# A change to a kernel

A Trainium2 kernel in Tile for eight cores. Each change is traced through the code before it is run; then its result is given, and at the end why.

## The inputs

From the reference program:

~~~python
D_MODEL = 1024
BATCH = 1
SEQ = 1024
DEPTH = 1
ATTN_WIDTH = D_MODEL // 2
ATTN_HEAD_DIM = 64
ATTN_QK_DIM = ATTN_HEAD_DIM // 2
ATTN_HEADS = ATTN_WIDTH // ATTN_HEAD_DIM
POOL_WIDTH = D_MODEL // 4
POOL_WINDOWS = (2, 4, 8, 16)
POOL_GROUPS = len(POOL_WINDOWS)
POOL_GROUP_DIM = POOL_WIDTH // POOL_GROUPS
CONV_WIDTH = D_MODEL // 4
CONV_GROUPS = 4
CONV_K = 3
MIX_WIDTH = ATTN_WIDTH + POOL_WIDTH + CONV_WIDTH
IN_WIDTH = 3 * ATTN_WIDTH + POOL_WIDTH + 3 * CONV_WIDTH
D_FF = ((8 * D_MODEL // 3 + 255) // 256) * 256
Q_BLOCK = 128
EPS = 1e-6
kernel_name = "hymba_style_diffattn_pool_shortconv_encoder"
_drawn_inputs = setup_float32
def setup_float32(seed: int = 0) -> dict:
    key = jax.random.key(0)
    ks = jax.random.split(key, 20)
    f32 = jnp.float32
    n = lambda k, shape, s: jax.random.normal(k, shape, f32) * s
    return {
        "x": n(ks[0], (BATCH, SEQ, D_MODEL), 1.0),
        "c": n(ks[1], (BATCH, D_MODEL), 1.0),
        "w_ada": n(ks[2], (DEPTH, D_MODEL, 6 * D_MODEL), D_MODEL ** -0.5),
        "b_ada": n(ks[3], (DEPTH, 6 * D_MODEL), 0.02),
        "g_mix": 1.0 + n(ks[4], (DEPTH, D_MODEL), 0.1),
        "w_in": n(ks[5], (DEPTH, D_MODEL, IN_WIDTH), D_MODEL ** -0.5),
        "lambda_q1": n(ks[6], (DEPTH, ATTN_QK_DIM), 0.1),
        "lambda_k1": n(ks[7], (DEPTH, ATTN_QK_DIM), 0.1),
        "lambda_q2": n(ks[8], (DEPTH, ATTN_QK_DIM), 0.1),
        "lambda_k2": n(ks[9], (DEPTH, ATTN_QK_DIM), 0.1),
        "g_subln": 1.0 + n(ks[10], (DEPTH, ATTN_WIDTH), 0.1),
        "w_pool": n(ks[11], (DEPTH, POOL_GROUPS, POOL_GROUP_DIM, POOL_GROUP_DIM), POOL_GROUP_DIM ** -0.5),
        "pool_scale": 1.0 + n(ks[12], (DEPTH, POOL_WIDTH), 0.1),
        "conv_w": n(ks[13], (DEPTH, CONV_K, CONV_WIDTH), 0.5),
        "w_out": n(ks[14], (DEPTH, MIX_WIDTH, D_MODEL), MIX_WIDTH ** -0.5),
        "g_ffn": 1.0 + n(ks[15], (DEPTH, D_MODEL), 0.1),
        "w_gate_up": n(ks[16], (DEPTH, D_MODEL, 2 * D_FF), D_MODEL ** -0.5),
        "w_down": n(ks[17], (DEPTH, D_FF, D_MODEL), D_FF ** -0.5),
        "g_final": 1.0 + n(ks[18], (D_MODEL,), 0.1),
    }
def setup_float32(seed=0):
    import zlib
    import numpy as np
    out = dict(_drawn_inputs(seed))
    spreads = {}
    factors = {'lambda_q1': 8.0, 'lambda_k1': 8.0, 'lambda_q2': 6.15, 'lambda_k2': 8.0}
    for name, (base, spread) in spreads.items():
        noise = np.random.default_rng([zlib.crc32(name.encode()), seed]).standard_normal(out[name].shape)
        drawn = base * np.exp(spread * noise) if base else spread * noise
        out[name] = __import__('jax').numpy.asarray(drawn.astype(out[name].dtype))
    for name, factor in factors.items():
        out[name] = (out[name] * factor).astype(out[name].dtype)
    return out
def setup_inputs():
    return {k: jnp.asarray(v).astype(jnp.bfloat16) for k, v in setup_float32(0).items()}
~~~

## The kernel

This version passes the check below.

~~~python
import contextlib
import numpy as np
import ml_dtypes
from concourse import bass, mybir
BF = mybir.dt.bfloat16
F32 = mybir.dt.float32
AF = mybir.ActivationFunctionType
ALU = mybir.AluOpType
AX = mybir.AxisListType
ds = bass.ds
EPS = 1e-6
LAMBDA_INIT = 0.2
QSCALE = 32 ** -0.5
GROUPS = [list(range(8))]
A8 = ("core_a", "core_b", "hbm")
def input_shard_spec():
    return {
        "x": (None, A8, None),
        "c": (None, A8),
        "w_ada": (None, A8, None),
        "g_subln": (None, A8),
    }
def _tables():
    bf = ml_dtypes.bfloat16
    pos = np.arange(1024)
    blk, r = (pos // 128) * 128.0, (pos % 128) * 1.0
    one = np.ones(1024)
    aug = np.zeros((8, 5, 3, 1024))
    ct = np.zeros((8, 128, 2, 128))
    edge = np.zeros((8, 128, 258))
    sel = np.zeros((128, 2, 128))
    for p in range(128):
        for h in range(2):
            sel[p, h, (p % 64) + 64 * h] = 1.0
    for h in range(8):
        s = 2.0 ** (-(h + 1))
        aug[h, :, 0] = [0 * one, -s * blk, -s * r, one, one]
        aug[h, :, 1] = [one, one, one, s * blk, s * r]
        aug[h, :, 2] = [one, -one, -one, -s * blk, -s * r]
        k = np.arange(128)[:, None]
        q = np.arange(128)[None, :]
        ck = -2.0 * s * np.maximum(0, k - q)
        for p in range(128):
            for hh in range(2):
                ct[h, p, hh] = ck[(p % 64) + 64 * hh]
        edge[h, :, 0] = float(h > 0)
        edge[h, :, 1] = float(h < 7)
        t = h * 128 + np.arange(128)
        for g, w in enumerate((2, 4, 8, 16)):
            lo = np.clip(t - w // 2, 0, 1024)
            hi = np.clip(t + w - w // 2, 0, 1024)
            b = 64 * (g % 2)
            edge[h, b:b + 64, 2 + 128 * (g // 2):130 + 128 * (g // 2)] = 1.0 / (hi - lo)
    return dict(
        aug=aug.astype(bf), ct=ct.astype(bf), sel=sel.astype(bf),
        ident=np.eye(128).astype(bf), edge=edge.astype(np.float32),
    )
def kernel(tc, ins, outs):
    with contextlib.ExitStack() as es:
        _body(tc, ins, outs, es)
def _body(tc, ins, outs, es):
    nc = tc.nc
    T = {k: nc.inline_tensor(v, name="tab_" + k) for k, v in _tables().items()}
    x, w_in, w_ada = ins["x"][0], ins["w_in"][0], ins["w_ada"][0]
    w_out, w_gu, w_dn = ins["w_out"][0], ins["w_gate_up"][0], ins["w_down"][0]
    out = outs[0][0]
    PE, ACT, DVE, POOL, SP = nc.tensor, nc.scalar, nc.vector, nc.gpsimd, nc.sync
    SYNC = mybir.DependencyInfo(mybir.DependencyClass.Sync, mybir.DependencyReason.DATA)
    per = es.enter_context(tc.sbuf_pool(name="per", bufs=1))
    wk = es.enter_context(tc.sbuf_pool(name="wk", bufs=2))
    wts = es.enter_context(tc.sbuf_pool(name="wts", bufs=1))
    early = contextlib.ExitStack()
    ea = early.enter_context(tc.sbuf_pool(name="ea", bufs=1))
    mid = es.enter_context(tc.sbuf_pool(name="mid", bufs=1, side="right"))
    wpo = es.enter_context(tc.sbuf_pool(name="wpo", bufs=1, side="right"))
    attn = contextlib.ExitStack()
    at_ = attn.enter_context(tc.sbuf_pool(name="at_", bufs=1, side="right"))
    es.enter_context(tc.manual_schedule())
    ACT.preload_act_table_set("natural_log_exp_and_others")
    xo = per.tile([128, 1024], BF, name="xo")
    SP.dma_start(out=xo[:], in_=x)
    crow = per.tile([1, 128], BF, name="crow")
    SP.dma_start(out=crow[:], in_=ins["c"][:, :])
    ident = per.tile([128, 128], BF, name="ident")
    SP.dma_start(out=ident[:], in_=T["ident"][:, :])
    wa = ea.tile([128, 48, 128], BF, name="wa")
    adav = w_ada.rearrange("p (m c) -> p m c", c=128)
    SP.dma_start(out=wa[:, 0:16, :], in_=adav[:, 0:16, :])
    pid = SP.partition_id()
    pid_g = POOL.partition_id()
    wr = ea.tile([128, 8, 192], BF, name="wr")
    for s in range(3):
        SP.dma_start(out=wr[:, :, s * 64:(s + 1) * 64],
                     in_=w_in[:, ds(pid * 64 + s * 512, 64)].rearrange("(j p) c -> p j c", p=128))
    sm = per.tile([72, 128], BF, name="sm")
    for (o, n, src) in ((0, 48, ins["b_ada"][0]), (48, 8, ins["g_mix"][0]), (56, 8, ins["g_ffn"][0]),
                        (64, 6, ins["conv_w"][0].rearrange("k c -> (k c)")), (70, 2, ins["pool_scale"][0])):
        ACT.dma_start(out=sm[o:o + n, :], in_=src.rearrange("(a p) -> a p", p=128))
    QK = at_.tile([128, 3, 1024], BF, name="QK")
    for p in range(2):
        SP.dma_start(out=QK[64 * p + 32:64 * p + 37], in_=T["aug"][ds(pid, 1)].rearrange("o a b c -> (o a) b c"))
    CT = at_.tile([128, 2, 128], BF, name="CT")
    SP.dma_start(out=CT[:], in_=T["ct"][ds(pid, 1)].rearrange("o a b c -> (o a) b c"))
    SEL = at_.tile([128, 2, 128], BF, name="SEL")
    SP.dma_start(out=SEL[:], in_=T["sel"][:, :, :])
    lv = per.tile([128, 4, 32], BF, name="lv")
    for i, nm in enumerate(("lambda_q1", "lambda_k1", "lambda_q2", "lambda_k2")):
        SP.dma_start(out=lv[:, i, :], in_=ins[nm][0].partition_broadcast(128))
    gb = per.tile([128, 64], BF, name="gb")
    SP.dma_start(out=gb[:], in_=ins["g_subln"][0].partition_broadcast(128))
    edge = mid.tile([128, 258], F32, name="edge")
    SP.dma_start(out=edge[:], in_=T["edge"][ds(pid, 1)].rearrange("o a b -> (o a) b"))
    wbd = mid.tile([128, 2, 128], BF, name="wbd")
    POOL.memset(wbd[:], 0.0)
    for g in range(4):
        b = 64 * (g % 2)
        SP.dma_start(out=wbd[b:b + 64, g // 2, b:b + 64], in_=ins["w_pool"][0, g])
    bulk, issued = [], []
    wpc = wpo.tile([128, 8, 1024], BF, name="wpc", offset=0)
    wo = wpo.tile([128, 8, 1024], BF, name="wo", offset=16384)
    NT = [(i * 512, 512) for i in range(5)] + [(2560, 256)]
    NF = len(NT)
    gsrc = w_gu.rearrange("(j p) c -> p j c", p=128)
    wg, wd = {}, {}
    for h in range(2):
        bulk.append(lambda h=h: SP.dma_start(out=wa[:, 16 + 16 * h:32 + 16 * h, :], in_=adav[:, 16 + 16 * h:32 + 16 * h, :]))
    for h in range(2):
        bulk.append(lambda h=h: SP.dma_start(out=wpc[:, 4 * h:4 * h + 4, :], in_=w_in[512 * h:512 * h + 512, 1536:2560].rearrange("(j p) c -> p j c", p=128)))
    for h in range(2):
        bulk.append(lambda h=h: SP.dma_start(out=wo[:, 4 * h:4 * h + 4, :], in_=w_out[512 * h:512 * h + 512, :].rearrange("(j p) c -> p j c", p=128)))
    def q_gu(pool, i):
        def go(b, h):
            o, n = NT[i]
            if i not in wg:
                wg[i] = pool().tile([128, 2, 8, n], BF, name=f"wg{i}")
            return SP.dma_start(out=wg[i][:, b, 4 * h:4 * h + 4], in_=gsrc[:, 4 * h:4 * h + 4, 2816 * b + o:2816 * b + o + n])
        for b in range(2):
            for h in range(2):
                bulk.append(lambda b=b, h=h: go(b, h))
    def q_dn(i):
        def go(h):
            o, n = NT[i]
            nj = n // 128
            if i not in wd:
                wd[i] = (pools["late1"].tile([128, nj, 1024], BF, name=f"wd{i}") if i < 4 else
                         wpo.tile([128, nj, 1024], BF, name=f"wd{i}", offset=20480 + 8192 * (i - 4)))
            s = slice(h * nj // 2, (h + 1) * nj // 2)
            return SP.dma_start(out=wd[i][:, s], in_=w_dn[o + s.start * 128:o + s.stop * 128, :].rearrange("(j p) c -> p j c", p=128))
        for h in range(2):
            bulk.append(lambda h=h: go(h))
    pools = {}
    for i in range(NF):
        q_gu((lambda: wts) if i < 4 else (lambda: pools["late2"]) if i == 4 else (lambda: pools["late1"]), i)
        if i > 0:
            q_dn(i - 1)
    q_dn(NF - 1)
    gfb = per.tile([128, 1024], BF, name="gfb")
    bulk.append(lambda: SP.dma_start(out=gfb[:], in_=ins["g_final"][:].partition_broadcast(128)))
    def pump(n, after=None):
        for _ in range(min(n, len(bulk))):
            d = bulk.pop(0)()
            if len(issued) >= 2:
                tc.add_manual_dep(d.ins, issued[-2].ins.name, SYNC, reason="pace")
            if after is not None:
                tc.add_manual_dep(d.ins, after.ins.name, SYNC, reason="gate")
                after = None
            issued.append(d)
    eps = per.tile([128, 1], F32, name="eps")
    DVE.memset(eps[:], EPS)
    one11 = per.tile([1, 1], BF, name="one11")
    DVE.memset(one11[:], 1.0)
    vaug = at_.tile([128, 8, 2, 65], BF, name="vaug")
    DVE.memset(vaug[:, :, :, 64:65], 1.0)
    G = ea.tile([128, 2, 10, 512], BF, name="G")
    for e in (0, 9):
        POOL.memset(G[:, :, e, :], 0.0)
    def rsqrt(dst, ss, n, tag):
        ln = wk.tile([128, dst.shape[1]], F32, name="ln", tag="ln" + tag)
        ACT.activation(out=ln[:], in_=ss, func=AF.Ln, bias=eps[:], scale=1.0 / n)
        return ACT.activation(out=dst, in_=ln[:], func=AF.Exp, scale=-0.5)
    xoT = per.tile([128, 8, 128], BF, name="xoT")
    madA = ea.tile([128, 8, 16], F32, name="madA")
    madB = per.tile([128, 8, 32], F32, name="madB")
    mpA = per.tile([128, 16], F32, name="mpA")
    mpB = per.tile([128, 32], F32, name="mpB")
    smT = per.tile([128, 72], F32, name="smT")
    modsA = per.tile([128, 16], F32, name="modsA")
    modsB = per.tile([128, 32], F32, name="modsB")
    A1 = per.tile([128, 8], F32, name="A1")
    A2 = per.tile([128, 8], F32, name="A2")
    sh1b = per.tile([128, 8], BF, name="sh1b")
    psA_ = contextlib.ExitStack()
    psA = psA_.enter_context(tc.psum_pool(name="psA", bufs=1, reuse_waits="tile"))
    pst = psA.tile([128, 512], F32, name="pst")
    tp = psA.tile([128, 8, 128], BF, name="tp")
    smp = psA.tile([128, 72], BF, name="smp")
    pq = [psA.tile([128, 512], F32, name=f"pq{h}") for h in range(2)]
    pvb = psA.tile([128, 64], F32, name="pvb")
    pv = psA.tile([128, 8, 64], F32, name="pv")
    PE.matmul(pst[:, 0:1], lhsT=crow[:], rhs=one11[:], start=True, stop=True)
    ce = per.tile([128, 1], F32, name="ce")
    cact = per.tile([128, 1], BF, name="cact")
    ss = per.tile([128, 2], F32, name="ss")
    junk = wk.tile([128, 1024], BF, name="junk", bufs=1)
    ACT.activation(out=junk[:, 0:512], in_=xo[:, 0:512], func=AF.Square, accum_out=ss[:, 0:1])
    DVE.scalar_tensor_tensor(out=junk[:, 512:1024], in0=xo[:, 512:1024], scalar=1.0, in1=xo[:, 512:1024],
                             op0=ALU.mult, op1=ALU.mult, accum_out=ss[:, 1:2])
    sst = per.tile([128, 1], F32, name="sst")
    DVE.tensor_tensor(out=sst[:], in0=ss[:, 0:1], in1=ss[:, 1:2], op=ALU.add)
    rs = per.tile([128, 1], F32, name="rs")
    rsqrt(rs[:], sst[:], 1024, "x")
    ACT.activation(out=ce[:], in_=pst[:, 0:1], func=AF.Exp, scale=-1.0)
    xs = wk.tile([128, 1024], BF, name="xs", bufs=1)
    for h in range(2):
        DVE.tensor_scalar(out=xs[:, h * 512:(h + 1) * 512], in0=xo[:, h * 512:(h + 1) * 512], scalar1=rs[:], scalar2=None, op0=ALU.mult)
    DVE.tensor_scalar(out=ce[:], in0=ce[:], scalar1=1.0, scalar2=None, op0=ALU.add)
    DVE.reciprocal(out=ce[:], in_=ce[:])
    DVE.tensor_tensor(out=cact[:], in0=pst[:, 0:1], in1=ce[:], op=ALU.mult)
    for j in range(8):
        PE.transpose(out=tp[:, j, :], in_=xs[:, j * 128:(j + 1) * 128], identity=ident[:])
    for m in range(16):
        PE.matmul(pst[:, 16 + m:17 + m], lhsT=wa[:, m, :], rhs=cact[:], start=True, stop=True)
    PE.transpose(out=smp[:], in_=sm[:], identity=ident[0:72, 0:72])
    DVE.tensor_copy(out=xoT[:, 0:4, :], in_=tp[:, 0:4, :])
    ACT.copy(out=xoT[:, 4:8, :], in_=tp[:, 4:8, :])
    DVE.tensor_copy(out=mpA[:], in_=pst[:, 16:32])
    ACT.copy(out=smT[:], in_=smp[:])
    with tc.collective(replica_groups=GROUPS, shared_outs=[madA[:], G[:, 0, 1:9, :], G[:, 1, 1:9, :]], sems=3) as cc:
        s0, s1, s2 = cc.sems
        pat = "R p f -> S p R f"
        i1 = cc.remote_dma_broadcast_einops(G[:, 0, 1:9, :], xoT[:, 0:4, :].rearrange("p a b -> p (a b)"), remote_sem=s1, repeat=pat)
        i0 = cc.remote_dma_broadcast_einops(madA[:], mpA[:], remote_sem=s0, repeat=pat)
        i2 = cc.remote_dma_broadcast_einops(G[:, 1, 1:9, :], xoT[:, 4:8, :].rearrange("p a b -> p (a b)"), remote_sem=s2, repeat=pat)
        cc.wait_inc(s0, i0, acquire=[madA[:]])
        cc.wait_inc(s1, i1, acquire=[G[:, 0, 1:9, :]])
        cc.wait_inc(s2, i2, acquire=[G[:, 1, 1:9, :]])
    DVE.tensor_reduce(out=modsA[:], in_=madA[:].rearrange("p r m -> p m r"), axis=AX.X, op=ALU.add)
    DVE.tensor_tensor(out=modsA[:], in0=modsA[:], in1=smT[:, 0:16], op=ALU.add)
    DVE.scalar_tensor_tensor(out=A1[:], in0=modsA[:, 8:16], scalar=1.0, in1=smT[:, 48:56], op0=ALU.add, op1=ALU.mult)
    DVE.tensor_copy(out=sh1b[:], in_=modsA[:, 0:8])
    ws = ea.tile([128, 8, 192], BF, name="ws")
    for j in range(8):
        DVE.tensor_scalar(out=ws[:, j, :], in0=wr[:, j, :], scalar1=A1[:, j:j + 1], scalar2=None, op0=ALU.mult)
    shr = ea.tile([128, 8, 128], BF, name="shr")
    DVE.tensor_copy(out=shr[:], in_=sh1b[:].unsqueeze(2).to_broadcast([128, 8, 128]))
    for j in range(8):
        PE.matmul(pst[:, 64:65], lhsT=wr[:, j, 0:128], rhs=sh1b[:, j:j + 1], start=(j == 0), stop=(j == 7))
    for j in range(8):
        PE.matmul(pvb[:], lhsT=shr[:, j, :], rhs=wr[:, j, 128:192], start=(j == 0), stop=(j == 7))
    qkb = per.tile([128, 1], F32, name="qkb")
    qkbs = per.tile([128, 1], F32, name="qkbs")
    vb = per.tile([128, 64], F32, name="vb")
    DVE.tensor_copy(out=qkb[:], in_=pst[:, 64:65])
    DVE.tensor_scalar(out=qkbs[:], in0=qkb[:], scalar1=QSCALE, scalar2=None, op0=ALU.mult)
    DVE.tensor_copy(out=vb[:], in_=pvb[:])
    lp = per.tile([128, 2, 32], F32, name="lp")
    ls = per.tile([128, 2], F32, name="ls")
    neglam = per.tile([128, 1], F32, name="neglam")
    gbs = per.tile([128, 64], F32, name="gbs")
    lv2 = lv[:].rearrange("p (a b) f -> p a b f", b=2)
    DVE.tensor_tensor(out=lp[:], in0=lv2[:, :, 0, :], in1=lv2[:, :, 1, :], op=ALU.mult)
    DVE.tensor_reduce(out=ls[:], in_=lp[:], axis=AX.X, op=ALU.add)
    ACT.activation(out=ls[:], in_=ls[:], func=AF.Exp)
    DVE.scalar_tensor_tensor(out=neglam[:], in0=ls[:, 1:2], scalar=-LAMBDA_INIT, in1=ls[:, 0:1],
                             op0=ALU.add, op1=ALU.subtract)
    DVE.tensor_scalar(out=gbs[:], in0=gb[:], scalar1=1.0 - LAMBDA_INIT, scalar2=None, op0=ALU.mult)
    Gv = G[:].rearrange("p a r (j c) -> p a r j c", c=128)
    def qk(j0, j1, h):
        for j in range(j0, j1):
            last = PE.matmul(pq[h][:], lhsT=ws[:, j, 0:128], rhs=Gv[:, j // 4, 1 + 4 * h:5 + 4 * h, j % 4, :],
                             start=(j == 0), stop=(j == 7), skip_group_check=True)
        return last
    qk(0, 4, 1)
    qk(0, 4, 0)
    gate = qk(4, 8, 1)
    qk(4, 8, 0)
    pump(7, after=gate)
    for h in (1, 0):
        sl = slice(h * 512, (h + 1) * 512)
        for p in range(2):
            q0, k0 = 32 * p, 64 + 32 * p
            ACT.activation(out=QK[64 * p:64 * p + 32, 0, sl], in_=pq[h][q0:q0 + 32, :], func=AF.Identity,
                           bias=qkbs[q0:q0 + 32, :], scale=QSCALE)
            DVE.tensor_scalar(out=QK[64 * p:64 * p + 32, 1, sl], in0=pq[h][k0:k0 + 32, :],
                              scalar1=qkb[k0:k0 + 32, :], scalar2=None, op0=ALU.add)
            POOL.tensor_copy(out=QK[64 * p:64 * p + 32, 2, sl], in_=QK[64 * p:64 * p + 32, 1, sl])
    def vproj(i0, i1):
        for i in range(i0, i1):
            for j in range(8):
                PE.matmul(pv[:, i, :], lhsT=Gv[:, j // 4, 1 + i, j % 4, :], rhs=ws[:, j, 128:192],
                          start=(j == 0), stop=(j == 7))
    vproj(0, 8)
    hown = mid.tile([128, 8, 144], BF, name="hown")
    for a in range(2):
        js = slice(4 * a, 4 * a + 4)
        POOL.tensor_scalar(out=hown[:, js, 0:8], in0=Gv[:, a, ds(pid_g, 1), :, 120:128].rearrange("p o j c -> p (o j) c"),
                           scalar1=1.0, scalar2=None, op0=ALU.mult)
        POOL.tensor_scalar(out=hown[:, js, 136:144], in0=Gv[:, a, ds(pid_g + 2, 1), :, 0:8].rearrange("p o j c -> p (o j) c"),
                           scalar1=1.0, scalar2=None, op0=ALU.mult)
    POOL.tensor_copy(out=hown[:, :, 8:136], in_=xoT[:])
    for j in range(8):
        POOL.tensor_scalar(out=hown[:, j, :], in0=hown[:, j, :], scalar1=A1[:, j:j + 1], scalar2=modsA[:, j:j + 1],
                           op0=ALU.mult, op1=ALU.add)
    POOL.tensor_scalar(out=hown[:, :, 0:8], in0=hown[:, :, 0:8], scalar1=edge[:, 0:1], scalar2=None, op0=ALU.mult)
    POOL.tensor_scalar(out=hown[:, :, 136:144], in0=hown[:, :, 136:144], scalar1=edge[:, 1:2], scalar2=None, op0=ALU.mult)
    asend = per.tile([128, 8, 64], BF, name="asend")
    arecv = per.tile([128, 8, 64], BF, name="arecv")
    mixT = per.tile([128, 8, 128], BF, name="mixT")
    gt1b = per.tile([128, 1024], BF, name="gt1b")
    gt2b = per.tile([128, 1024], BF, name="gt2b")
    AT = at_.tile([128, 8, 64], F32, name="AT")
    asq = per.tile([128, 8], F32, name="asq")
    ars = per.tile([128, 8], F32, name="ars")
    mT = per.tile([32, 128], BF, name="mT")
    up = mid.tile([128, 2, 144], F32, name="up")
    xc = mid.tile([128, 2, 144], F32, name="xc")
    cc_ = mid.tile([128, 2, 144], F32, name="cc_")
    bg = mid.tile([128, 2, 144], F32, name="bg")
    yc = mid.tile([128, 2, 128], F32, name="yc")
    psA_.close()
    psB_ = contextlib.ExitStack()
    psB = psB_.enter_context(tc.psum_pool(name="psB", bufs=1, reuse_waits="tile"))
    Stiles = {}
    red = {}
    PT = {}
    def S(t, p, h):
        qt = 7 - t
        if (t, p, h) not in Stiles:
            Stiles[t, p, h] = psB.tile([128, 512], F32, name="S", bufs=3)
        s = Stiles[t, p, h]
        r0 = 64 * p
        R = slice(r0, r0 + 37)
        qs = slice(qt * 128, (qt + 1) * 128)
        a, b = h * 512, (h + 1) * 512
        d0, d1 = qt * 128, (qt + 1) * 128
        if a < d0:
            e = min(b, d0)
            PE.matmul(s[:, 0:e - a], lhsT=QK[R, 0, qs], rhs=QK[R, 1, a:e], start=True, stop=True)
        if b > d1:
            z = max(a, d1)
            PE.matmul(s[:, z - a:512], lhsT=QK[R, 0, qs], rhs=QK[R, 2, z:b], start=True, stop=True)
        if a <= d0 < b:
            PE.matmul(s[:, d0 - a:d1 - a], lhsT=QK[R, 0, qs], rhs=QK[R, 1, d0:d1], start=True, stop=False)
            for hh in range(2):
                PE.matmul(s[:, d0 - a:d1 - a], lhsT=CT[r0:r0 + 64, hh, :], rhs=SEL[r0:r0 + 64, hh, :],
                          start=False, stop=(hh == 1))
    def mx(t, p, h):
        if t not in red:
            red[t] = wk.tile([128, 2, 2], F32, name="red")
        DVE.tensor_reduce(out=red[t][:, p, h:h + 1], in_=Stiles.pop((t, p, h))[:], axis=AX.X, op=ALU.max)
    nms = {}
    def nmax(t):
        nms[t] = wk.tile([128, 2], BF, name="nm")
        DVE.tensor_reduce(out=nms[t][:], in_=red.pop(t)[:], axis=AX.X, op=ALU.max, negate=True)
    OB = {}
    def ob():
        if not OB:
            OB[0] = psB.tile([128, 512], F32, name="OB")
        return OB[0]
    def mr(t):
        qt = 7 - t
        for p in range(2):
            r = 64 * p + 32
            PE.matmul(ob()[r:r + 1, 384:512], lhsT=nms[t][:, p:p + 1], rhs=ident[:], start=True, stop=True)
        nms.pop(t)
    def mrc(t):
        qt = 7 - t
        for p in range(2):
            r = 64 * p + 32
            ACT.copy(out=QK[r:r + 1, 0, qt * 128:(qt + 1) * 128], in_=ob()[r:r + 1, 384:512])
    ST = {}
    def st(t, g):
        qt = 7 - t
        for p in range(2):
            ST[t, g, p] = psB.tile([128, 4, 128], F32, name="ST", bufs=3)
        qs = slice(qt * 128, (qt + 1) * 128)
        for ki in range(4):
            kt = 4 * g + ki
            ks = slice(kt * 128, (kt + 1) * 128)
            for p in range(2):
                r0 = 64 * p
                R = slice(r0, r0 + 37)
                PE.matmul(ST[t, g, p][:, ki, :], lhsT=QK[R, 2 if kt > qt else 1, ks], rhs=QK[R, 0, qs],
                          start=True, stop=(kt != qt))
                if kt == qt:
                    for hh in range(2):
                        PE.matmul(ST[t, g, p][:, ki, :], lhsT=SEL[r0:r0 + 64, hh, :], rhs=CT[r0:r0 + 64, hh, :],
                                  start=False, stop=(hh == 1))
    def ex(t, g):
        if t not in PT:
            PT[t] = at_.tile([128, 2, 8, 128], BF, name="PT", bufs=2)
        for p in range(2):
            ACT.activation(out=PT[t][:, p, 4 * g:4 * g + 4, :], in_=ST.pop((t, g, p))[:], func=AF.Exp)
    def pvm(t):
        o = 192 * (t % 2)
        for p in range(2):
            for kt in range(8):
                PE.matmul(ob()[:, o + 65 * p:o + 65 * p + 65], lhsT=PT[t][:, p, kt, :], rhs=vaug[:, kt, p, :],
                          start=(kt == 0), stop=(kt == 7))
        PT.pop(t)
    def comb(t):
        o = 192 * (t % 2)
        O = ob()[:, o:o + 130].rearrange("q (p c) -> q p c", p=2)
        rc = wk.tile([128, 2], F32, name="rc")
        DVE.reciprocal(out=rc[:], in_=O[:, :, 64])
        tt = wk.tile([128, 64], F32, name="tt")
        DVE.tensor_scalar(out=tt[:], in0=O[:, 0, 0:64], scalar1=rc[:, 0:1], scalar2=None, op0=ALU.mult)
        DVE.scalar_tensor_tensor(out=AT[:, t, :], in0=O[:, 1, 0:64], scalar=rc[:, 1:2], in1=tt[:], op0=ALU.mult, op1=ALU.add)
        jk = wk.tile([128, 64], F32, name="jk")
        DVE.scalar_tensor_tensor(out=jk[:], in0=AT[:, t, :], scalar=1.0, in1=AT[:, t, :], op0=ALU.mult, op1=ALU.mult,
                                 accum_out=asq[:, t:t + 1])
    def subln(t0, t1):
        rsqrt(ars[:, t0:t1], asq[:, t0:t1], 64, "a")
        for t in range(t0, t1):
            DVE.scalar_tensor_tensor(out=asend[:, 7 - t, :], in0=AT[:, t, :], scalar=ars[:, t:t + 1],
                                     in1=gbs[:], op0=ALU.mult, op1=ALU.mult)
    def misc(dt=F32, n=512):
        return psB.tile([128, n], dt, name="misc")
    def f_ada():
        pt = misc()
        for m in range(32):
            PE.matmul(pt[:, m:m + 1], lhsT=wa[:, 16 + m, :], rhs=cact[:], start=True, stop=True)
        ACT.copy(out=mpB[:], in_=pt[:, 0:32])
        with tc.collective(replica_groups=GROUPS, shared_outs=[madB[:]], sems=1) as cc:
            inc = cc.remote_dma_broadcast_einops(madB[:], mpB[:], remote_sem=cc.sems[0], repeat="R p f -> S p R f")
            cc.wait_inc(cc.sems[0], inc, acquire=[madB[:]])
    def f_mods():
        DVE.tensor_reduce(out=modsB[:], in_=madB[:].rearrange("p r m -> p m r"), axis=AX.X, op=ALU.add)
        DVE.tensor_tensor(out=modsB[:], in0=modsB[:], in1=smT[:, 16:48], op=ALU.add)
        DVE.scalar_tensor_tensor(out=A2[:], in0=modsB[:, 16:24], scalar=1.0, in1=smT[:, 56:64], op0=ALU.add, op1=ALU.mult)
        mb = wk.tile([128, 32], BF, name="mb")
        DVE.tensor_copy(out=mb[:], in_=modsB[:])
        pt = misc(BF, 128)
        PE.transpose(out=pt[0:32, :], in_=mb[:], identity=ident[:])
        ACT.copy(out=mT[:], in_=pt[0:32, :])
    def f_row(m0, dst, h):
        pt = misc()
        for jj in range(4):
            m = m0 + 4 * h + jj
            PE.matmul(pt[:, jj * 128:(jj + 1) * 128], lhsT=ident[0:32, m:m + 1].to_broadcast([32, 128]), rhs=mT[:],
                      start=True, stop=True)
        ACT.copy(out=dst[:, h * 512:(h + 1) * 512], in_=pt[:])
    def f_pc(m, dst):
        pt = misc()
        for j in range(8):
            PE.matmul(pt[:, 0:144], lhsT=wpc[:, j, m * 128:(m + 1) * 128], rhs=hown[:, j, :], start=(j == 0), stop=(j == 7))
        ACT.copy(out=dst, in_=pt[:, 0:144])
    s2t = mid.tile([128, 2, 143], F32, name="s2t")
    s4t = mid.tile([128, 2, 141], F32, name="s4t")
    s8t = mid.tile([128, 137], F32, name="s8t")
    s16t = mid.tile([128, 129], F32, name="s16t")
    dT = mid.tile([128, 2, 128], BF, name="dT")
    def f_pool():
        POOL.tensor_tensor(out=s2t[:], in0=up[:, :, 0:143], in1=up[:, :, 1:144], op=ALU.add)
        POOL.tensor_tensor(out=s4t[:], in0=s2t[:, :, 0:141], in1=s2t[:, :, 2:143], op=ALU.add)
        POOL.tensor_tensor(out=s8t[:], in0=s4t[:, 1, 0:137], in1=s4t[:, 1, 4:141], op=ALU.add)
        POOL.tensor_tensor(out=s16t[:], in0=s8t[:, 0:129], in1=s8t[:, 8:137], op=ALU.add)
        tot = [s2t[0:64, 0, 7:135], s4t[64:128, 0, 6:134], s8t[0:64, 4:132], s16t[64:128, 0:128]]
        for g in range(4):
            P = slice(64 * (g % 2), 64 * (g % 2) + 64)
            m_ = wk.tile([128, 128], F32, name="m_")
            c0 = 2 + 128 * (g // 2)
            POOL.tensor_tensor(out=m_[P, :], in0=tot[g], in1=edge[P, c0:c0 + 128], op=ALU.mult)
            POOL.tensor_tensor(out=dT[P, g // 2, :], in0=m_[P, :], in1=up[P, g // 2, 8:136], op=ALU.subtract)
    def f_conv(t):
        u = wk.tile([128, 144], F32, name="u")
        POOL.tensor_tensor(out=u[:], in0=cc_[:, t, :], in1=xc[:, t, :], op=ALU.mult)
        tm = wk.tile([128, 128], F32, name="tm")
        POOL.tensor_scalar(out=yc[:, t, :], in0=u[:, 7:135], scalar1=smT[:, 64 + t:65 + t], scalar2=None, op0=ALU.mult)
        for k in (1, 2):
            POOL.tensor_scalar(out=tm[:], in0=u[:, 7 + k:135 + k], scalar1=smT[:, 64 + 2 * k + t:65 + 2 * k + t], scalar2=None, op0=ALU.mult)
            POOL.tensor_tensor(out=yc[:, t, :], in0=yc[:, t, :], in1=tm[:], op=ALU.add)
        POOL.tensor_tensor(out=mixT[:, 6 + t, :], in0=yc[:, t, :], in1=bg[:, t, 8:136], op=ALU.mult)
    def f_wbd():
        pt = misc()
        for t in range(2):
            PE.matmul(pt[:, t * 128:(t + 1) * 128], lhsT=wbd[:, t, :], rhs=dT[:, t, :], start=True, stop=True)
        for t in range(2):
            ACT.activation(out=mixT[:, 4 + t, :], in_=pt[:, t * 128:(t + 1) * 128], func=AF.Copy, scale=smT[:, 70 + t:71 + t])
    fill = {
        0: [f_ada],
        1: [lambda: f_pc(0, up[:, 0, :]), lambda: f_pc(1, up[:, 1, :])],
        2: [lambda: f_pc(6, xc[:, 0, :]), lambda: f_pc(4, cc_[:, 0, :]), f_pool],
        3: [lambda: f_pc(2, bg[:, 0, :]), lambda: f_pc(7, xc[:, 1, :]), lambda: f_conv(0)],
        4: [lambda: f_pc(5, cc_[:, 1, :]), lambda: f_pc(3, bg[:, 1, :]), lambda: f_conv(1)],
        5: [f_mods, f_wbd],
        6: [lambda: f_row(0, gt1b, 0), lambda: f_row(0, gt1b, 1)],
        7: [lambda: f_row(24, gt2b, 0), lambda: f_row(24, gt2b, 1)],
    }
    blocks = ((0, 1), (1, 1), (0, 0), (1, 0))
    for (p, h) in blocks[0:2]:
        S(0, p, h)
    DVE.tensor_tensor(out=vaug[:, :, 0, 0:64], in0=pv[:], in1=vb[:].unsqueeze(1).to_broadcast([128, 8, 64]), op=ALU.add)
    DVE.tensor_scalar(out=vaug[:, :, 1, 0:64], in0=vaug[:, :, 0, 0:64], scalar1=neglam[:], scalar2=None, op0=ALU.mult)
    for (p, h) in blocks[0:2]:
        mx(0, p, h)
    for (p, h) in blocks[2:4]:
        S(0, p, h)
        mx(0, p, h)
    nmax(0)
    for (p, h) in blocks[0:2]:
        S(1, p, h)
    mr(0)
    mrc(0)
    early_closed = False
    for t in range(8):
        st(t, 0)
        if t < 7:
            S(t + 1, *blocks[2])
            mx(t + 1, *blocks[0])
        ex(t, 0)
        if t > 0:
            pvm(t - 1)
            comb(t - 1)
        st(t, 1)
        if t < 7:
            S(t + 1, *blocks[3])
            for b in blocks[1:4]:
                mx(t + 1, *b)
            nmax(t + 1)
        ex(t, 1)
        if t == 4:
            subln(0, 4)
        if t < 6:
            for b in blocks[0:2]:
                S(t + 2, *b)
        for f in fill[t]:
            f()
        if t == 1:
            early.close()
            pools["late1"] = es.enter_context(tc.sbuf_pool(name="late1", bufs=1, reuse_waits="tile"))
        if t == 1:
            pump(18)
        if t < 7:
            mr(t + 1)
            mrc(t + 1)
    pvm(7)
    comb(7)
    subln(4, 8)
    psB_.close()
    attn.close()
    pools["late2"] = es.enter_context(tc.sbuf_pool(name="late2", bufs=1, side="right", reuse_waits="tile"))
    with tc.collective(replica_groups=GROUPS, shared_outs=[arecv[:]], sems=1) as cc:
        inc = cc.remote_dma_broadcast_einops(arecv[:], asend[:], remote_sem=cc.sems[0], rearrange="R p S f -> S p R f")
        cc.wait_inc(cc.sems[0], inc, acquire=[arecv[:]])
    h2T = xoT
    x1 = per.tile([128, 1024], F32, name="x1")
    psC_ = contextlib.ExitStack()
    psC = psC_.enter_context(tc.psum_pool(name="psC", bufs=1, reuse_waits="tile"))
    py = [psC.tile([128, 512], F32, name=f"py{h}") for h in range(2)]
    pa = psC.tile([128, 4, 128], BF, name="pa")
    for h in range(2):
        for n, j in enumerate((4, 5, 6, 7)):
            PE.matmul(py[h][:], lhsT=mixT[:, j, :], rhs=wo[:, j, h * 512:(h + 1) * 512], start=(n == 0), stop=False,
                      skip_group_check=True)
    av = arecv[:].rearrange("p r f -> p (r f)")
    for j in range(4):
        gate = PE.transpose(out=pa[:, j, :], in_=av[:, j * 128:(j + 1) * 128], identity=ident[:])
    pump(100, after=gate)
    DVE.tensor_copy(out=mixT[:, 0:4, :], in_=pa[:])
    s1v = per.tile([128, 2], F32, name="s1v")
    for h in range(2):
        sl = slice(h * 512, (h + 1) * 512)
        for j in range(4):
            PE.matmul(py[h][:], lhsT=mixT[:, j, :], rhs=wo[:, j, sl], start=False, stop=(j == 3), skip_group_check=True)
        DVE.tensor_tensor(out=x1[:, sl], in0=py[h][:], in1=gt1b[:, sl], op=ALU.mult)
        DVE.tensor_tensor(out=x1[:, sl], in0=x1[:, sl], in1=xo[:, sl], op=ALU.add)
        jk2 = wk.tile([128, 1024], BF, name="junk", bufs=1)
        ACT.activation(out=jk2[:, 0:512], in_=x1[:, sl], func=AF.Square, accum_out=s1v[:, h:h + 1])
    s1t = per.tile([128, 1], F32, name="s1t")
    r1 = per.tile([128, 1], F32, name="r1")
    DVE.tensor_tensor(out=s1t[:], in0=s1v[:, 0:1], in1=s1v[:, 1:2], op=ALU.add)
    rsqrt(r1[:], s1t[:], 1024, "1")
    xs = wk.tile([128, 1024], BF, name="xs", bufs=1)
    pa2 = psC.tile([128, 8, 128], BF, name="pa2")
    for h in range(2):
        DVE.tensor_scalar(out=xs[:, h * 512:(h + 1) * 512], in0=x1[:, h * 512:(h + 1) * 512], scalar1=r1[:], scalar2=None, op0=ALU.mult)
    for j in range(8):
        PE.transpose(out=pa2[:, j, :], in_=xs[:, j * 128:(j + 1) * 128], identity=ident[:])
        if j % 2 == 0:
            DVE.tensor_scalar(out=h2T[:, j, :], in0=pa2[:, j, :], scalar1=A2[:, j:j + 1], scalar2=modsB[:, 8 + j:9 + j],
                              op0=ALU.mult, op1=ALU.add)
        else:
            ACT.activation(out=h2T[:, j, :], in_=pa2[:, j, :], func=AF.Identity, scale=A2[:, j:j + 1],
                           bias=modsB[:, 8 + j:9 + j])
    ACT.preload_act_table_set("silu_and_others")
    psC_.close()
    psD = es.enter_context(tc.psum_pool(name="psD", bufs=1, reuse_waits="tile"))
    pgu = [[psD.tile([128, 4, 128], F32, name=f"pgu{b}{i}") for b in range(2)] for i in range(2)]
    pd = [psD.tile([128, 512], F32, name=f"pd{h}") for h in range(2)]
    aT = {}
    def gateup(i):
        o, n = NT[i]
        nj = n // 128
        t = pgu[i % 2]
        for b in range(2):
            for f in range(nj):
                for j in range(8):
                    PE.matmul(t[b][:, f, :], lhsT=wg[i][:, b, j, f * 128:(f + 1) * 128], rhs=h2T[:, j, :],
                              start=(j == 0), stop=(j == 7))
        sg = wk.tile([128, 4, 128], F32, name="sg")
        ACT.activation(out=sg[:, 0:nj], in_=t[0][:, 0:nj], func=AF.Silu)
        aT[i] = wk.tile([128, 4, 128], BF, name="aT")
        DVE.tensor_tensor(out=aT[i][:, 0:nj], in0=t[1][:, 0:nj], in1=sg[:, 0:nj], op=ALU.mult)
    def down(i, h):
        nj = NT[i][1] // 128
        for j in range(nj):
            PE.matmul(pd[h][:], lhsT=aT[i][:, j, :], rhs=wd[i][:, j, h * 512:(h + 1) * 512],
                      start=(i == 0 and j == 0), stop=(i == NF - 1 and j == nj - 1), skip_group_check=True)
    for i in range(NF):
        gateup(i)
        if 0 < i < NF - 1:
            for h in range(2):
                down(i - 1, h)
    ACT.preload_act_table_set("natural_log_exp_and_others")
    x2 = wpo.tile([128, 1024], F32, name="x2", offset=16384)
    s2v = per.tile([128, 2], F32, name="s2v")
    for h in range(2):
        down(NF - 2, h)
        down(NF - 1, h)
        sl = slice(h * 512, (h + 1) * 512)
        DVE.tensor_tensor(out=x2[:, sl], in0=pd[h][:], in1=gt2b[:, sl], op=ALU.mult)
        DVE.tensor_tensor(out=x2[:, sl], in0=x2[:, sl], in1=x1[:, sl], op=ALU.add)
        jk2 = wk.tile([128, 1024], BF, name="junk", bufs=1)
        ACT.activation(out=jk2[:, 0:512], in_=x2[:, sl], func=AF.Square, accum_out=s2v[:, h:h + 1])
    s2s = per.tile([128, 1], F32, name="s2s")
    r2 = per.tile([128, 1], F32, name="r2")
    DVE.tensor_tensor(out=s2s[:], in0=s2v[:, 0:1], in1=s2v[:, 1:2], op=ALU.add)
    rsqrt(r2[:], s2s[:], 1024, "1")
    osb = wk.tile([128, 1024], BF, name="xs", bufs=1)
    for h in range(2):
        sl = slice(h * 512, (h + 1) * 512)
        os_ = osb[:, sl]
        ev = wpo.tile([128, 8, 512], BF, name=f"ev{h}", offset=8192 * h)
        DVE.scalar_tensor_tensor(out=os_, in0=x2[:, sl], scalar=r2[:], in1=gfb[:, sl], op0=ALU.mult, op1=ALU.mult)
        with tc.collective(replica_groups=GROUPS, shared_outs=[ev[:]], sems=1) as cc:
            inc = cc.remote_dma_broadcast_einops(ev[:], os_, remote_sem=cc.sems[0], repeat="R p f -> S p R f")
            cc.wait_inc(cc.sems[0], inc, acquire=[ev[:]])
        SP.dma_start(out=out[:, sl].rearrange("(r p) f -> p r f", p=128), in_=ev[:])
~~~

## The check

Each version is built for the chip and then run in the instruction-level simulator with its race detector on. The run must end, and the outputs must be finite and agree with the reference within bounds. A version can fail by a data race, a semaphore race, a deadlock, NaN or inf, wrong values, a read of memory that it has not written, or a refusal by the build. The simulator fills memory that was never written with NaN and refuses most reads of bytes that still belong to an earlier tile. Tile gives a tile its slot at its first write; tiles of one tag take their slots in the order in which the code first writes them, while other ready work may be reordered; a deadlock over slots is found when the kernel is built.

## Change 1, to the kernel above

~~~diff
--- before.py
+++ after.py
@@ -98,6 +98,8 @@
         ACT.dma_start(out=sm[o:o + n, :], in_=src.rearrange("(a p) -> a p", p=128))
     QK = at_.tile([128, 3, 1024], BF, name="QK")
     for p in range(2):
+        DVE.memset(QK[64 * p + 32:64 * p + 64], 0.0)
+    for p in range(2):
         SP.dma_start(out=QK[64 * p + 32:64 * p + 37], in_=T["aug"][ds(pid, 1)].rearrange("o a b c -> (o a) b c"))
     CT = at_.tile([128, 2, 128], BF, name="CT")
     SP.dma_start(out=CT[:], in_=T["ct"][ds(pid, 1)].rearrange("o a b c -> (o a) b c"))
@@ -159,8 +161,8 @@
     def pump(n, after=None):
         for _ in range(min(n, len(bulk))):
             d = bulk.pop(0)()
-            if len(issued) >= 2:
-                tc.add_manual_dep(d.ins, issued[-2].ins.name, SYNC, reason="pace")
+            if len(issued) >= 3:
+                tc.add_manual_dep(d.ins, issued[-3].ins.name, SYNC, reason="pace")
             if after is not None:
                 tc.add_manual_dep(d.ins, after.ins.name, SYNC, reason="gate")
                 after = None
@@ -197,6 +199,12 @@
     pq = [psA.tile([128, 512], F32, name=f"pq{h}") for h in range(2)]
     pvb = psA.tile([128, 64], F32, name="pvb")
     pv = psA.tile([128, 8, 64], F32, name="pv")
+    wz = per.tile([128, 512], BF, name="wz")
+    DVE.memset(wz[:], 0.0)
+    def warm(pt, n):
+        for _ in range(n):
+            PE.matmul(pt[:], lhsT=wz[:, 0:128], rhs=wz[:], start=True, stop=True)
+    dmy = psA.tile([128, 512], F32, name="dmy")
     PE.matmul(pst[:, 0:1], lhsT=crow[:], rhs=one11[:], start=True, stop=True)
     ce = per.tile([128, 1], F32, name="ce")
     cact = per.tile([128, 1], BF, name="cact")
@@ -216,11 +224,13 @@
     DVE.tensor_scalar(out=ce[:], in0=ce[:], scalar1=1.0, scalar2=None, op0=ALU.add)
     DVE.reciprocal(out=ce[:], in_=ce[:])
     DVE.tensor_tensor(out=cact[:], in0=pst[:, 0:1], in1=ce[:], op=ALU.mult)
+    warm(dmy, 8)
     for j in range(8):
         PE.transpose(out=tp[:, j, :], in_=xs[:, j * 128:(j + 1) * 128], identity=ident[:])
     for m in range(16):
         PE.matmul(pst[:, 16 + m:17 + m], lhsT=wa[:, m, :], rhs=cact[:], start=True, stop=True)
     PE.transpose(out=smp[:], in_=sm[:], identity=ident[0:72, 0:72])
+    warm(dmy, 10)
     DVE.tensor_copy(out=xoT[:, 0:4, :], in_=tp[:, 0:4, :])
     ACT.copy(out=xoT[:, 4:8, :], in_=tp[:, 4:8, :])
     DVE.tensor_copy(out=mpA[:], in_=pst[:, 16:32])
@@ -228,8 +238,8 @@
     with tc.collective(replica_groups=GROUPS, shared_outs=[madA[:], G[:, 0, 1:9, :], G[:, 1, 1:9, :]], sems=3) as cc:
         s0, s1, s2 = cc.sems
         pat = "R p f -> S p R f"
+        i0 = cc.remote_dma_broadcast_einops(madA[:], mpA[:], remote_sem=s0, repeat=pat)
         i1 = cc.remote_dma_broadcast_einops(G[:, 0, 1:9, :], xoT[:, 0:4, :].rearrange("p a b -> p (a b)"), remote_sem=s1, repeat=pat)
-        i0 = cc.remote_dma_broadcast_einops(madA[:], mpA[:], remote_sem=s0, repeat=pat)
         i2 = cc.remote_dma_broadcast_einops(G[:, 1, 1:9, :], xoT[:, 4:8, :].rearrange("p a b -> p (a b)"), remote_sem=s2, repeat=pat)
         cc.wait_inc(s0, i0, acquire=[madA[:]])
         cc.wait_inc(s1, i1, acquire=[G[:, 0, 1:9, :]])
@@ -240,13 +250,14 @@
     DVE.tensor_copy(out=sh1b[:], in_=modsA[:, 0:8])
     ws = ea.tile([128, 8, 192], BF, name="ws")
     for j in range(8):
-        DVE.tensor_scalar(out=ws[:, j, :], in0=wr[:, j, :], scalar1=A1[:, j:j + 1], scalar2=None, op0=ALU.mult)
-    shr = ea.tile([128, 8, 128], BF, name="shr")
-    DVE.tensor_copy(out=shr[:], in_=sh1b[:].unsqueeze(2).to_broadcast([128, 8, 128]))
+        if j % 5 < 3:
+            DVE.tensor_scalar(out=ws[:, j, :], in0=wr[:, j, :], scalar1=A1[:, j:j + 1], scalar2=None, op0=ALU.mult)
+        else:
+            ACT.activation(out=ws[:, j, :], in_=wr[:, j, :], func=AF.Copy, scale=A1[:, j:j + 1])
     for j in range(8):
         PE.matmul(pst[:, 64:65], lhsT=wr[:, j, 0:128], rhs=sh1b[:, j:j + 1], start=(j == 0), stop=(j == 7))
     for j in range(8):
-        PE.matmul(pvb[:], lhsT=shr[:, j, :], rhs=wr[:, j, 128:192], start=(j == 0), stop=(j == 7))
+        PE.matmul(pvb[:], lhsT=sh1b[:, j:j + 1].to_broadcast([128, 128]), rhs=wr[:, j, 128:192], start=(j == 0), stop=(j == 7))
     qkb = per.tile([128, 1], F32, name="qkb")
     qkbs = per.tile([128, 1], F32, name="qkbs")
     vb = per.tile([128, 64], F32, name="vb")
@@ -279,10 +290,19 @@
         sl = slice(h * 512, (h + 1) * 512)
         for p in range(2):
             q0, k0 = 32 * p, 64 + 32 * p
-            ACT.activation(out=QK[64 * p:64 * p + 32, 0, sl], in_=pq[h][q0:q0 + 32, :], func=AF.Identity,
-                           bias=qkbs[q0:q0 + 32, :], scale=QSCALE)
-            DVE.tensor_scalar(out=QK[64 * p:64 * p + 32, 1, sl], in0=pq[h][k0:k0 + 32, :],
-                              scalar1=qkb[k0:k0 + 32, :], scalar2=None, op0=ALU.add)
+            if h == 1:
+                ACT.activation(out=QK[64 * p:64 * p + 32, 1, sl], in_=pq[h][k0:k0 + 32, :], func=AF.Identity,
+                               bias=qkb[k0:k0 + 32, :])
+                ACT.activation(out=QK[64 * p:64 * p + 32, 0, sl], in_=pq[h][q0:q0 + 32, :], func=AF.Identity,
+                               bias=qkbs[q0:q0 + 32, :], scale=QSCALE)
+            else:
+                DVE.tensor_scalar(out=QK[64 * p:64 * p + 32, 1, sl], in0=pq[h][k0:k0 + 32, :],
+                                  scalar1=qkb[k0:k0 + 32, :], scalar2=None, op0=ALU.add)
+        for p in range(2):
+            q0 = 32 * p
+            if h == 0:
+                DVE.tensor_scalar(out=QK[64 * p:64 * p + 32, 0, sl], in0=pq[h][q0:q0 + 32, :],
+                                  scalar1=QSCALE, scalar2=qkbs[q0:q0 + 32, :], op0=ALU.mult, op1=ALU.add)
             POOL.tensor_copy(out=QK[64 * p:64 * p + 32, 2, sl], in_=QK[64 * p:64 * p + 32, 1, sl])
     def vproj(i0, i1):
         for i in range(i0, i1):
@@ -329,7 +349,7 @@
             Stiles[t, p, h] = psB.tile([128, 512], F32, name="S", bufs=3)
         s = Stiles[t, p, h]
         r0 = 64 * p
-        R = slice(r0, r0 + 37)
+        R = slice(r0, r0 + 64)
         qs = slice(qt * 128, (qt + 1) * 128)
         a, b = h * 512, (h + 1) * 512
         d0, d1 = qt * 128, (qt + 1) * 128
@@ -379,7 +399,7 @@
             ks = slice(kt * 128, (kt + 1) * 128)
             for p in range(2):
                 r0 = 64 * p
-                R = slice(r0, r0 + 37)
+                R = slice(r0, r0 + 64)
                 PE.matmul(ST[t, g, p][:, ki, :], lhsT=QK[R, 2 if kt > qt else 1, ks], rhs=QK[R, 0, qs],
                           start=True, stop=(kt != qt))
                 if kt == qt:
@@ -403,12 +423,16 @@
         O = ob()[:, o:o + 130].rearrange("q (p c) -> q p c", p=2)
         rc = wk.tile([128, 2], F32, name="rc")
         DVE.reciprocal(out=rc[:], in_=O[:, :, 64])
+        yield
         tt = wk.tile([128, 64], F32, name="tt")
         DVE.tensor_scalar(out=tt[:], in0=O[:, 0, 0:64], scalar1=rc[:, 0:1], scalar2=None, op0=ALU.mult)
+        yield
         DVE.scalar_tensor_tensor(out=AT[:, t, :], in0=O[:, 1, 0:64], scalar=rc[:, 1:2], in1=tt[:], op0=ALU.mult, op1=ALU.add)
+        yield
         jk = wk.tile([128, 64], F32, name="jk")
         DVE.scalar_tensor_tensor(out=jk[:], in0=AT[:, t, :], scalar=1.0, in1=AT[:, t, :], op0=ALU.mult, op1=ALU.mult,
                                  accum_out=asq[:, t:t + 1])
+        yield
     def subln(t0, t1):
         rsqrt(ars[:, t0:t1], asq[:, t0:t1], 64, "a")
         for t in range(t0, t1):
@@ -488,55 +512,62 @@
         7: [lambda: f_row(24, gt2b, 0), lambda: f_row(24, gt2b, 1)],
     }
     blocks = ((0, 1), (1, 1), (0, 0), (1, 0))
-    for (p, h) in blocks[0:2]:
-        S(0, p, h)
+    for b in blocks[0:2]:
+        S(0, *b)
+    for b in blocks[0:2]:
+        mx(0, *b)
+    for b in blocks[2:4]:
+        S(0, *b)
+        mx(0, *b)
+    nmax(0)
     DVE.tensor_tensor(out=vaug[:, :, 0, 0:64], in0=pv[:], in1=vb[:].unsqueeze(1).to_broadcast([128, 8, 64]), op=ALU.add)
-    DVE.tensor_scalar(out=vaug[:, :, 1, 0:64], in0=vaug[:, :, 0, 0:64], scalar1=neglam[:], scalar2=None, op0=ALU.mult)
-    for (p, h) in blocks[0:2]:
-        mx(0, p, h)
-    for (p, h) in blocks[2:4]:
-        S(0, p, h)
-        mx(0, p, h)
-    nmax(0)
-    for (p, h) in blocks[0:2]:
-        S(1, p, h)
+    for b in blocks[0:2]:
+        S(1, *b)
     mr(0)
     mrc(0)
-    early_closed = False
+    DVE.tensor_scalar(out=vaug[:, :, 1, 0:64], in0=vaug[:, :, 0, 0:64], scalar1=neglam[:], scalar2=None, op0=ALU.mult)
+    none = iter(())
     for t in range(8):
+        cb = comb(t - 1) if t > 0 else none
         st(t, 0)
         if t < 7:
             S(t + 1, *blocks[2])
             mx(t + 1, *blocks[0])
+            mx(t + 1, *blocks[1])
         ex(t, 0)
         if t > 0:
             pvm(t - 1)
-            comb(t - 1)
+        next(cb, None)
         st(t, 1)
         if t < 7:
             S(t + 1, *blocks[3])
-            for b in blocks[1:4]:
-                mx(t + 1, *b)
+            mx(t + 1, *blocks[2])
+            next(cb, None)
+            mx(t + 1, *blocks[3])
+            next(cb, None)
             nmax(t + 1)
+        for _ in cb:
+            pass
         ex(t, 1)
         if t == 4:
             subln(0, 4)
+        for f in fill[t]:
+            f()
         if t < 6:
             for b in blocks[0:2]:
                 S(t + 2, *b)
-        for f in fill[t]:
-            f()
         if t == 1:
             early.close()
             pools["late1"] = es.enter_context(tc.sbuf_pool(name="late1", bufs=1, reuse_waits="tile"))
-        if t == 1:
-            pump(18)
+            pump(8)
         if t < 7:
             mr(t + 1)
             mrc(t + 1)
     pvm(7)
-    comb(7)
+    for _ in comb(7):
+        pass
     subln(4, 8)
+    warm(misc(), 6)
     psB_.close()
     attn.close()
     pools["late2"] = es.enter_context(tc.sbuf_pool(name="late2", bufs=1, side="right", reuse_waits="tile"))
@@ -553,6 +584,7 @@
         for n, j in enumerate((4, 5, 6, 7)):
             PE.matmul(py[h][:], lhsT=mixT[:, j, :], rhs=wo[:, j, h * 512:(h + 1) * 512], start=(n == 0), stop=False,
                       skip_group_check=True)
+    warm(psC.tile([128, 512], F32, name="dmy2"), 6)
     av = arecv[:].rearrange("p r f -> p (r f)")
     for j in range(4):
         gate = PE.transpose(out=pa[:, j, :], in_=av[:, j * 128:(j + 1) * 128], identity=ident[:])
~~~

### Trace

1. The hunks in order.
- QK: two DVE memsets on partitions 32..63 and 96..127, ahead of the aug DMAs.
- `pump`: the pace dependency reaches back three DMAs instead of two.
- New `wz` (per, 1024 B), `warm`, and PSUM tile `dmy` in psA; 8 and 10 dummy matmuls.
- Collective: i0 is started before i1.
- `ws`: j=3,4 go to ACT; `shr` is removed and pvb's lhsT becomes a broadcast view.
- QK evacuation: half 1 on ACT, half 0 on DVE.
- `S` and `st`: contraction rows 37 become 64.
- `comb` becomes a generator; the loop, the vaug writes and the fills are reordered; `pump(18)` becomes `pump(8)`; warm matmuls go to `misc()` and `dmy2`.

2. QK rows. Who writes rows 37..63 of each half before the 64-row reads? `DVE.memset(QK[64 * p + 32:64 * p + 64], 0.0)` covers all three planes. The DMA then overwrites 32..36 (and 96..100), traced after the memset, so it is a tracked write-after-write. Rows 0..31 come from evacuation. The added products are 0×0, hence finite and neutral. K=64 at partitions 0 or 64 matches the CT/SEL matmuls' span. Row 32 of plane 0 is still rewritten by `mrc`. Closed by the memset.

3. Pump counts. The list holds wa 2, wpc 2, wo 2, gate/up 24, down 12, gfb 1: 43. `pump(7)` takes six and the first wg0 piece. `pump(8)` takes three of wg0, four of wg1 and half of wd0, whose pool `late1` is opened on the line above. `pump(100)` takes the other 28, with late2 open by then. Can it hang? wd4 at offset 20480 covers wo columns j=2.., still read by later py matmuls; the release depends on all accessors, so that SP DMA waits for PE. Those matmuls need mixT and arecv, neither from a later SP load. The DMAs behind it feed `down` and the final multiply, which come later still. The pace only looks backwards. No cycle.

4. SBUF in bytes, each tile rounded to 32.
- per: 23008 without `wz`, 24032 with it.
- wk: ln tags 192, junk and xs 4096, red/nm/rc 192, tt and jk 1024, mb 128, m_ 1024, u 1152, tm 1024, sg 4096, aT 2048: 14976.
- wts: 65536.
- ea: wa 12288, wr 3072, G 20480, madA 512, ws 3072: 39424 without `shr`. late1: 4×8192 + 8192 = 40960, the larger.
- mid 13440, wpo 32768, at_ 6144+512+512+2080+2048+8192 = 19488.

Total 24032+14976+65536+40960+13440+32768+19488 = 211200. The Trainium skill's SBUF page gives about 208 KiB usable, leaving about 1,600. The old peak, with ea at 41472, was 210688. It fits.

5. PSUM banks. psA: pst, tp, smp, pq0, pq1, pvb, pv, dmy: exactly 8. psB: S 3, OB 1, ST 3, misc 1: 8, unchanged. psC: py 2, pa, pa2, dmy2: 5. The dummy operands are [128,128] and [128,512] bf16 with a 2 KiB fp32 output, one bank; `wz` is zeroed on DVE first. `start=True` clears bits only in its own bank, which holds no other tile. Nothing reads dmy, and its later reuse by psB starts with a PE write or tracked wait.

6. pv and the bank handover. The vaug add that reads pv now follows all of `mx(0, ...)` and `nmax(0)` on DVE. Would an S slot on pv's bank deadlock, with PE waiting on an add queued behind the mx of that same S? psA first writes run pst, dmy, tp, smp, pvb, pq1, pq0, pv, so pv is eighth. If banks follow first writes, S takes the first three, OB the fourth, ST three, misc the eighth. If they follow the `tile()` calls, pv is seventh. In neither order do the three S slots meet pv. misc or ST would wait on the add, and the DVE work ahead of that add needs only S(0). No cycle. dmy and tp shift only among banks already finished with, or read by completed evacuations.

7. Collective. i0, i1, i2 keep separate semaphores s0, s1, s2 and separate outputs; each `wait_inc` still names its own pair. mpA is written on DVE before the block. The order is identical on all cores. No shared count arises.

8. ws and pvb. j%5<3 selects 0,1,2,5,6,7 for DVE; 3 and 4 take ACT Copy with a [128,1] scale, SBUF to SBUF. All eight columns are written. `sh1b[:, j:j+1].to_broadcast([128, 128])` has column step 0, inside the step range for weights that the TensorE page of the Trainium skill gives (-1023 to 1024). `f_row` uses the same form, and the values equal `shr`'s.

9. Evacuation. h=1: ACT writes plane 1 from rows 64/96 with bias qkb, then plane 0 with scale and qkbs. h=0: DVE writes plane 1 for both p, then plane 0 as q·QSCALE + qkbs, the same formula. Each pq bank is now read by one engine only. POOL copies plane 1 to plane 2 after both writes; it touches SBUF alone. All 2×2×3 blocks are covered.

10. S slots. S numbers: t=0 uses 0..3, S(1,b0), S(1,b1) are 4, 5. At t=0, S(1,b2) is 6 on slot 0 (held by 3, already reduced); mx of 4 and 5 follow; S(1,b3) is 7 on slot 1, freed by mx of 4, which sits earlier on DVE. S(2,b0), S(2,b1) are 8, 9 on slots 2 and 0, freed by mx of 5 and 6. A middle trip repeats this shifted by four. At t=6, S(7,b0), S(7,b1) were issued at t=5; at t=7 nothing more is popped. All four red entries precede `nmax`. S(t+2) reads its own query columns before their row 32 is set; moving it behind the fill still leaves it before `mr(t+2)`.

11. Generator. `cb = comb(t - 1)` runs nothing until `next`, which comes after `pvm(t-1)`. At t=0 `none` yields nothing. At t=1..6 three `next` calls emit reciprocal, tt and AT, and the for loop emits the square. At t=7 the loop drains the remaining three pieces. Is asq complete for `subln(0, 4)`? comb(3) drains at t=4 before it. comb(7) drains before `subln(4, 8)`. OB's other half and columns 384.. are disjoint in bytes, and same-bank access is serialized by tracking. DVE's reciprocal waits on pvm, which waits on ex(t-1) and vaug, both earlier. PE's st(t,1) waits only on ex(t,0). No cycle.

12. vaug second copy. Its DVE write comes after `mrc(0)`, but before the loop; pvm(0) at t=1 reads it. The ones column is untouched.

13. Weighing. No fault was found. The riskiest new access is the 64-row read of QK, closed by the memset of rows 32..63 and 96..127. Next are the moved pv read, which no S slot blocks under the orders examined, and the SBUF total, about 1,600 bytes under the limit. The forecast is that the version passes.

Verdict before the run: it passes the check (chance of passing: 88 in 100).

### Result

The version deadlocked.

~~~text
concourse.bass_interp.DeadlockException: Deadlock detected!
Core 0, ins I-450, BassTilePoolBoundary (release boundary of pool psA) from kernel.py::340 deadlocked waiting for instruction I-480, InstTensorTensor from kernel.py::523 to complete in instruction I-450
Core 0, ins I-450, BassTilePoolBoundary (release boundary of pool psA) from kernel.py::340 deadlocked waiting for instruction I-1935, BassTileRelease from test.py::544 to start in instruction I-450
Core 0, ins I-451, BassTilePoolBoundary (alloc boundary of pool psB) from kernel.py::342 deadlocked waiting for instruction I-450, BassTilePoolBoundary (release boundary of pool psA) from kernel.py::340 to start in instruction I-451
Core 0, ins I-460, InstMatmult from kernel.py::358 deadlocked waiting for instruction I-451, BassTilePoolBoundary (alloc boundary of pool psB) from kernel.py::342 to complete in instruction I-460
Core 0, ins I-461, InstMatmult from kernel.py::363 deadlocked waiting for instruction I-451, BassTilePoolBoundary (alloc boundary of pool psB) from kernel.py::342 to complete in instruction I-461
Core 0, ins I-461, InstMatmult from kernel.py::363 deadlocked waiting for instruction I-460, InstMatmult from kernel.py::358 to start in instruction I-461
Core 0, ins I-462, InstMatmult from kernel.py::365 deadlocked waiting for instruction I-451, BassTilePoolBoundary (alloc boundary of pool psB) from kernel.py::342 to complete in instruction I-462
Core 0, ins I-462, InstMatmult from kernel.py::365 deadlocked waiting for instruction I-461, InstMatmult from kernel.py::363 to start in instruction I-462
Core 0, ins I-462, InstMatmult from kernel.py::365 deadlocked waiting for instruction I-460, InstMatmult from /
~~~

## Trying a fix

The message says that I-450, the release boundary of psA (line 340), waits for I-480, the `InstTensorTensor` of line 523: the vaug add that reads `pv`, a psA tile. It also waits for release I-1935, likely pv's. The psB alloc boundary I-451 waits for I-450, and the S matmuls I-460 to I-462 wait for I-451; the message is cut there. The change moved the add behind four `mx(0, ...)` and `nmax(0)` on DVE. Those reductions need S(0), so the add waits for matmuls that wait for the add. Step 6 compared single banks, but the boundary holds every S until all psA reads end. The repair here puts the add ahead of the first `mx`. The vaug multiply reads no PSUM and can stay. The other psA reads precede the S code.

~~~diff
--- before.py
+++ after.py
@@ -515,4 +515,5 @@
     for b in blocks[0:2]:
         S(0, *b)
+    DVE.tensor_tensor(out=vaug[:, :, 0, 0:64], in0=pv[:], in1=vb[:].unsqueeze(1).to_broadcast([128, 8, 64]), op=ALU.add)
     for b in blocks[0:2]:
         mx(0, *b)
@@ -521,5 +522,4 @@
         mx(0, *b)
     nmax(0)
-    DVE.tensor_tensor(out=vaug[:, :, 0, 0:64], in0=pv[:], in1=vb[:].unsqueeze(1).to_broadcast([128, 8, 64]), op=ALU.add)
     for b in blocks[0:2]:
         S(1, *b)
~~~

The add now needs only `vproj` and `vb`, both earlier, so psA can be released and S(0) can start before DVE reaches its first `mx`. This is the add's place in the passing kernel. PSUM and SBUF totals do not change. The remaining risk is a fault that the deadlock hid: the longer pace of the bulk loads or the 64-row reads. The recount of slots and the generator order shows none, so a pass is likely. Chance of passing: 88 in 100.

The patched version passed the check.

The run confirms that with the add ahead of the first `mx` the deadlock is gone and no second fault shows; it tests no other hunk alone, and the patched version was not run on a chip. The patch cures the fault for the check. It gives up the change's placing of the add behind `nmax(0)`: the first reductions again stand behind it on DVE. Ahead of the first `S(0, *b)` would do as well.

## Why change 1 failed

The deciding rule, that a first write in psB waits at the release boundary of psA, in spite of `reuse_waits="tile"`, comes from the message. The printed lines end before the way back from the add to S: that part is read from the code, where under `manual_schedule` each engine keeps its traced order and the `mx` calls ahead of the add on DVE read S tiles. The patched run, which differs only in the add's place, bears it out. Before the change, the add stood between the first two `S(0, ...)` calls and their `mx`, so DVE reached it without needing any S tile.

On a chip. The build stops while the instructions are being ordered, so no program exists and nothing reaches a chip.

The trace in hindsight. Step 6 went wrong. It asked the right question, whether PE waits on an add "queued behind the mx of that same S", then closed it with "In neither order do the three S slots meet pv". It assumed without checking that S waits only for the former owner of its own bank. The code prints `psA_.close()` and a new `psB` before the first `S`, with the `pv` read after both; tracing that close as one boundary over the psA tiles would have exposed the fault, whichever banks S receives. The step's own line "misc or ST would wait on the add" rests on the same per-bank picture: S waits too.

Step 5 says that dmy's "later reuse by psB starts with a PE write or tracked wait", and does not ask what the pool boundary waits for. Step 13 inherits the error of step 6 where it says of the moved pv read that "no S slot blocks" it, and so do its finding of no fault and its forecast. Step 12 holds: the second vaug write does not read `pv`, and the patched version passes with it left where the change put it.

To carry over. When a read of a closed pool's tile moves later on its engine, check whether anything that it now waits for, by its engine's order or for its operands, needs a tile of the pool opened in its place. As the message shows, the new pool's boundary can wait for a reader of an old pool's tile, and the new pool's first write waits for that boundary, so bank assignments alone do not settle it.
